# A change to a kernel

A Trainium2 kernel in raw Bass. Each change is traced through the code before it is run; then its result is given, and at the end why.

## The inputs

From the reference program:

~~~python
D_MODEL = 1024
BATCH = 1
SEQ = 256
DEPTH = 2
ATTN_HEAD_DIM = 64
ATTN_HEADS = D_MODEL // (2 * ATTN_HEAD_DIM)
ATTN_WIDTH = ATTN_HEADS * 2 * ATTN_HEAD_DIM
Q_BLOCK = 128
NUM_BUCKETS = 32
MAX_EXACT = NUM_BUCKETS // 2
MAX_DISTANCE = 128
SSD_D_INNER = 2 * D_MODEL
SSD_HEAD_DIM = 64
SSD_HEADS = SSD_D_INNER // SSD_HEAD_DIM
SSD_GROUPS = 4
SSD_D_STATE = 128
SSD_CONV = 4
SSD_CHUNK = 128
SSD_CONV_DIM = SSD_D_INNER + 2 * SSD_GROUPS * SSD_D_STATE
SSD_IN_DIM = 2 * SSD_D_INNER + 2 * SSD_GROUPS * SSD_D_STATE + SSD_HEADS
FFN_DIM = D_MODEL * 7 // 2
N_EXPERTS = 8
TOP_K = 2
NORM_EPS = 1e-6
kernel_name = "hybrid_diffattn_ssd_moe"
_drawn_inputs = setup_inputs
def setup_inputs(seed: int = 0) -> dict:
    key = jax.random.key(seed)
    ks = iter(jax.random.split(key, 40))
    n_even = (DEPTH + 1) // 2
    n_odd = DEPTH // 2
    def nrm(shape, scale):
        return jax.random.normal(next(ks), shape, jnp.float32) * scale
    def gain(shape):
        return 1.0 + nrm(shape, 0.02)
    dt0 = jnp.exp(jax.random.uniform(next(ks), (n_odd, SSD_HEADS), jnp.float32)
                  * (math.log(0.1) - math.log(0.001)) + math.log(0.001))
    dt_bias = dt0 + jnp.log(-jnp.expm1(-dt0))
    a_log = jnp.log(jax.random.uniform(next(ks), (n_odd, SSD_HEADS), jnp.float32, minval=1.0, maxval=16.0))
    return {
        "x": nrm((BATCH, SEQ, D_MODEL), 1.0),
        "rel_bias": nrm((NUM_BUCKETS, ATTN_HEADS), 0.5),
        "norm_mix": gain((DEPTH, D_MODEL)),
        "norm_ffn": gain((DEPTH, D_MODEL)),
        "attn_w_in": nrm((n_even, D_MODEL, 3 * ATTN_WIDTH), D_MODEL ** -0.5),
        "attn_q_gain": gain((n_even, ATTN_HEAD_DIM)),
        "attn_k_gain": gain((n_even, ATTN_HEAD_DIM)),
        "attn_lambda": nrm((n_even, 4, ATTN_HEAD_DIM), 0.1),
        "attn_subln": gain((n_even, 2 * ATTN_HEAD_DIM)),
        "attn_w_out": nrm((n_even, ATTN_WIDTH, D_MODEL), ATTN_WIDTH ** -0.5),
        "ffn_w_gate": nrm((n_even, D_MODEL, FFN_DIM), D_MODEL ** -0.5),
        "ffn_w_up": nrm((n_even, D_MODEL, FFN_DIM), D_MODEL ** -0.5),
        "ffn_w_down": nrm((n_even, FFN_DIM, D_MODEL), FFN_DIM ** -0.5),
        "ssd_w_in": nrm((n_odd, D_MODEL, SSD_IN_DIM), D_MODEL ** -0.5),
        "ssd_conv_w": nrm((n_odd, SSD_CONV, SSD_CONV_DIM), SSD_CONV ** -0.5),
        "ssd_conv_b": nrm((n_odd, SSD_CONV_DIM), 0.02),
        "ssd_dt_bias": dt_bias,
        "ssd_a_log": a_log,
        "ssd_d": gain((n_odd, SSD_HEADS)),
        "ssd_norm": gain((n_odd, SSD_D_INNER)),
        "ssd_w_out": nrm((n_odd, SSD_D_INNER, D_MODEL), SSD_D_INNER ** -0.5),
        "moe_router": nrm((n_odd, D_MODEL, N_EXPERTS), D_MODEL ** -0.5),
        "moe_w_gate": nrm((n_odd, N_EXPERTS, D_MODEL, FFN_DIM), D_MODEL ** -0.5),
        "moe_w_up": nrm((n_odd, N_EXPERTS, D_MODEL, FFN_DIM), D_MODEL ** -0.5),
        "moe_w_down": nrm((n_odd, N_EXPERTS, FFN_DIM, D_MODEL), FFN_DIM ** -0.5),
    }
def setup_inputs(seed=0):
    import zlib
    import numpy as np
    out = dict(_drawn_inputs(seed))
    spreads = {}
    factors = {}
    for name, (base, spread) in spreads.items():
        noise = np.random.default_rng([zlib.crc32(name.encode()), seed]).standard_normal(out[name].shape)
        drawn = base * np.exp(spread * noise) if base else spread * noise
        out[name] = __import__('jax').numpy.asarray(drawn.astype(out[name].dtype))
    for name, factor in factors.items():
        out[name] = (out[name] * factor).astype(out[name].dtype)
    return out
~~~

## The kernel

This version passes the check below. Parts that the changes do not touch are left out, as marked.

~~~python
import math
from contextlib import ExitStack
import numpy as np
import concourse.bass as bass
from concourse import mybir
F32 = mybir.dt.float32
F32R = mybir.dt.float32r
I32 = mybir.dt.int32
ALU = mybir.AluOpType
ACT = mybir.ActivationFunctionType
AX_X = mybir.AxisListType.X
P = 128
D = 1024
KD = D // P
T = 256
TT = T // P
# ... lines 17 to 21 left out
GROUPS = 4
NSTATE = 128
SH = 32
HPG = SH // GROUPS
# ... lines 26 to 38 left out
SLOT = 4096
# ... lines 40 to 47 left out
NORM_MIX, NORM_FFN, CONV_B, SSD_NORM, SUBLN, Q_GAIN, K_GAIN = 0, 16, 32, 56, 72, 73, 74
# ... lines 49 to 85 left out
class Chain:
    def __init__(self, eng, sem):
        self.eng, self.sem, self.n = eng, sem, 0
    def link(self, ins):
        self.n += 1
        ins.then_inc(self.sem, 1)
        self.eng.wait_ge(self.sem, self.n)
class Banks:
# ... lines 94 to 97 left out
    def plan(self, name, bank, tile=None):
        self.at[name] = (bank, self.count[bank], self.fulls[bank], tile)
        self.count[bank] += 1
        self.fulls[bank] += tile is None
    def claim(self, pe, name):
        b, k = self.at[name][:2]
        if k:
            pe.wait_ge(self.free[b], k)
    def finish(self, ins, name):
        assert self.at[name][3] is None
        ins.then_inc(self.full[self.at[name][0]], 1)
    def ready(self, eng, name):
        b, _, k, tile = self.at[name]
        if tile:
            self.tile_end(eng, tile)
        else:
            eng.wait_ge(self.full[b], k + 1)
    def release(self, ins, name):
        ins.then_inc(self.free[self.at[name][0]], 1)
    def released(self, eng, name):
        b, k = self.at[name][:2]
        eng.wait_ge(self.free[b], k + 1)
# ... lines 120 to 154 left out
def hybrid_trunk(nc, x, rel_bias, norm_mix, norm_ffn, attn_w_in, attn_q_gain, attn_k_gain, attn_lambda,
# ... lines 156 to 165 left out
    with ExitStack() as ctx:
        def sb(name, shape, dt=F32):
            return ctx.enter_context(nc.sbuf_tensor(name, shape, dt))
        def sem(name):
            return ctx.enter_context(nc.semaphore(name))
# ... lines 171 to 179 left out
        tables = sb("tables", [P, 768])
# ... lines 181 to 187 left out
        h2 = act_parts(0, 2, KD, T)
        in2 = [act_parts(at, 2, 4, T) for at in (4096, 0, 2048)]
        hTg = act_parts(2048, 2, KD, SLOTS)
        ehidT = act_parts(2048 + 1536, 2, 2, 4, SLOTS)
        HEAD = KD * T
        SLOT_AT = 4 * HEAD
        mem = sb("mem", [P, SLOT_AT + RING * SLOT])
        xT = mem[:, 0:HEAD].rearrange("p (k t) -> p k t", k=KD)
        hT = mem[:, HEAD:2 * HEAD].rearrange("p (k t) -> p k t", k=KD)
# ... lines 197 to 200 left out
        def carve(spec, region, at, end):
            got = []
            for shape in spec:
                n = int(np.prod(shape))
                v = region[:, at:at + n]
                if len(shape) > 1:
                    names = " ".join("abc"[:len(shape)])
                    v = v.rearrange(f"p ({names}) -> p {names}", **{"abc"[i]: s for i, s in enumerate(shape)})
                got.append(v)
                at += n
            assert at <= end, (at, end)
            return got
        LAYER = (mem, 2 * HEAD, SLOT_AT + 3 * SLOT)
        qT, kT, V, oT, bias, A, L, lam_in, st, sqb, rq = carve(
            [(HEADS, T), (HEADS, T), (TT, D), (HEADS, T), (HEADS, T), (2, 384), (2, 2 * 384), (4 * HD,), (2, 16),
# ... lines 216 to 224 stand in the diff
        hankel = slot_mem(3)[:, TT * D:SLOT].rearrange("p (h t) -> p h t", h=HEADS)
        AT = slot_mem(3)[:, 0:HEADS * 384].rearrange("p (h n) -> p h n", h=HEADS)
# ... lines 227 to 232 stand in the diff
        lg, oh, tw, rj, cj, router = carve(
            [(TT, E), (4, TT * E), (12, TT * E), (TT, JOBS + 1), (TT, JOBS + 1), (KD, E)], tables, 0, 768)
        next_token, this_token = flag[0:SLOTS, 2:3], flag[0:SLOTS, 3:4]
        next_weight, this_weight = small[0:SLOTS, 41:42], small[0:SLOTS, 42:43]
        dense_in_slot = [sum(1 for n in range(1, ND) if DENSE_SLOT[n % DENSE_RING] == s) for s in range(RING)]
        def weights_landed(eng, n, q):
            slot = DENSE_SLOT[n % DENSE_RING]
# ... lines 240 to 251 left out
        def C(name, n=P):
            a, b = CONSTS[name]
            return cst[0:n, a:b]
        bank = [ctx.enter_context(nc.psum_tensor(f"bank{b}", [P, 512], F32)) for b in range(8)]
# ... lines 256 to 261 left out
        B = Banks(full, free, dense_tile_end)
        DENSE_NORM = {("attn_out", 1): 1, ("ffn_down", NC_F - 1): 2}
        CONV_TILES = [("ssd_b", 0), ("ssd_c", 0)] + [("ssd_x", t) for t in range(4)]
        B.plan("mix", 2)
        for i in range(4):
            B.plan(("x", i), 4 + i)
        B.plan("rowsB", 4), B.plan("rowsA", 5), B.plan("dcol", 6), B.plan("ubias", 7)
        B.plan(("ms", 0), 6)
        for at in range(28):
            if at == BIAS_AT:
                for i in range(4):
                    B.plan(("bias", i), 4 + i % 2)
            if at in QK_MEAN_AT:
                for hf in range(2):
                    B.plan(("qk_ms", 2 * QK_MEAN_AT[at] + hf), 6 + hf)
            if at in SCORES_AT:
                for m in range(2):
                    B.plan(("s", SCORES_AT[at], m), 4 + m)
            if at in TURN_AT:
                B.plan(("at", TURN_AT[at]), 6)
            if at in VALUES_AT:
                B.plan(("o", VALUES_AT[at]), VALUES_BANK[VALUES_AT[at]])
            if at in O_MEAN_AT:
                B.plan(("o_ms", O_MEAN_AT[at]), 6)
            if at % 4 == 0 and at < 24:
                t = at // 4
                for hf in range(2):
                    if t < 4:
                        B.plan(("qk", 2 * t + hf), 2 * (t % 2) + hf, ("attn_k" if t % 2 else "attn_q", t // 2))
                    else:
                        B.plan(("v", 2 * t - 8 + hf), 2 * (t % 2) + hf, ("attn_v", t - 4))
        for b in range(4):
            B.plan(("attn_acc", b), b, ("attn_out", 1) if b == 3 else None)
        B.plan(("ms", 1), 0)
        for c in range(NC_F):
            for hf in range(2):
                B.plan(("g", c, hf), 4 + hf, ("ffn_gate", c)), B.plan(("u", c, hf), 6 + hf, ("ffn_up", c))
        for b in range(4):
            B.plan(("ffn_acc", b), b, ("ffn_down", NC_F - 1) if b == 3 else None)
        B.plan(("ms", 2), 0), B.plan("dt", 1), B.plan("acs", 2)
        for i in range(12):
            B.plan(("conv", i), 4 + i % 4, CONV_TILES[i // 2])
        for g in range(GROUPS):
            B.plan(("xn", g, 0), 1), B.plan(("cb", g), 0), B.plan(("xn", g, 1), 2)
# ... lines 306 to 314 stand in the diff
        for b in range(4):
            B.plan(("ssd_acc", b), b, ("ssd_out", 3) if b == 3 else None)
        B.plan(("ms", 3), 4)
        for i in range(4):
            B.plan(("xnat", i), i)
        for i in range(4):
            B.plan(("hnat", i), 4 + i)
        B.plan("logits", 0), B.plan("rank", 1), B.plan("list0", 7)
        dense_uses = list(B.count)
        J = Banks(full, free, None)
        for c in range(NC_F):
            J.plan(("g", c), c % 2), J.plan(("hidT", c), 6)
        J.plan(("gather", 0), 1), J.plan(("gather", 1), 3)
        J.plan("list", 7)
# ... lines 329 to 369 left out
        taps_done = sem("taps_done")
        z_scaled = sem("z_scaled")
        rstd_ready = sem("rstd_ready")
        h_ready = sem("h_ready")
        qk_sq, qk_rstd = sem("qk_sq"), sem("qk_rstd")
        lam_dot, lam_exp, lam_ready = sem("lam_dot"), sem("lam_exp"), sem("lam_ready")
        logit_ready, p_ready, attn_ready = sem("logit_ready"), sem("p_ready"), sem("attn_ready")
        o_sq, o_rstd, o_ready, o_hi, o_lo = sem("o_sq"), sem("o_rstd"), sem("o_ready"), sem("o_hi"), sem("o_lo")
# ... lines 378 to 385 stand in the diff
        place_ready = sem("place_ready")
        list_ready, this_ready = sem("list_ready"), sem("this_ready")
        in_h_rows, in_hrow = sem("in_h_rows"), sem("in_hrow")
        summed = sem("summed")
        hg_hi = sem("hg_hi")
        hid_hi = sem("hid_hi")
        hid_ready = sem("hid_ready")
# ... lines 393 to 408 left out
        def view(kind, s):
            by_rows = kind.endswith("out") or kind.endswith("down")
            return slot_mem(s).rearrange("p (k n) -> p k n", k=4 if by_rows else KD)
        def expert_source(kind, c, e):
            if kind == "down":
                w = moe_w_down.rearrange("o e (c k p) n -> (o e) c p k n", k=4, p=P)
                return w[bass.ds(e, 1), c].rearrange("a p k n -> (a p) k n")
            w = (moe_w_gate if kind == "gate" else moe_w_up).rearrange("o e (k p) n -> (o e) p k n", p=P)
            return w[bass.ds(e, 1), :, :, 512 * c:512 * (c + 1)].rearrange("a p k n -> (a p) k n")
# ... lines 418 to 424 left out
        def _(sp):
# ... lines 426 to 439 left out
            sp.dma_start(small[0:SH, 16:17], ssd_d[0].rearrange("(n a) -> n a", a=1)).then_inc(in_misc, 16)
            sp.dma_start(relb[0:BUCKETS, :], rel_bias).then_inc(in_misc, 16)
            sp.dma_start(onehot[:, :], hot).then_inc(in_misc, 16)
            sp.dma_start(lam_in, attn_lambda.rearrange("o a d -> o (a d)").broadcast_to([P, 4 * HD])).then_inc(in_lam, 16)
# ... lines 444 to 450 left out
            def job_tiles(e, job, first):
                for m, (kind, c) in enumerate(ET):
# ... lines 453 to 455 left out
                    elif slot == 3:
                        B.ready(sp, ("y_ms", GROUPS - 1))
                    elif slot < 3:
                        sp.wait_ge(y_ready, GROUPS)
# ... lines 460 to 472 left out
        def _(pool):
            B.released(pool, "ubias")
            pool.dma_start(scratch[:, 0:NDIST], ubias[:, :]).then_inc(in_scratch, 16)
            pool.wait_ge(in_scratch, 16)
            pool.dma_start(hankel[:, :, :],
                           bass.AP(scratch.tensor, 0, [[1, P], [512, HEADS], [1, T]])).then_inc(in_hankel, 16)
            B.released(pool, ("attn_acc", 3))
            pool.dma_start(wdt[:, :, :], W_IN[:, 2 * DI + 2 * GROUPS * NSTATE:]
                           .rearrange("(k p) n -> p k n", p=P)).then_inc(in_dt, 16)
            pool.dma_start(alog[:, 0, :], ssd_a_log[0:1, :].broadcast_to([P, SH])).then_inc(in_dt, 16)
            pool.dma_start(alog[:, 1, :], ssd_dt_bias[0:1, :].broadcast_to([P, SH])).then_inc(in_dt, 16)
            pool.dma_start(router[:, :, :], moe_router[0].rearrange("(k p) n -> p k n", p=P)).then_inc(in_router, 16)
            pool.wait_ge(in_dt, 48)
            nc.gpsimd.tensor_tensor(wdt[:, :, :], wdt[:, :, :],
                                    colB[:, NORM_MIX + KD:NORM_MIX + 2 * KD].unsqueeze(2).broadcast_to([P, KD, SH]),
                                    ALU.mult).then_inc(wdt_ready, 1)
            for c in range(NC_F):
                for hf in range(2):
                    pool.wait_ge(gate_silu_done, 2 * c + hf + 1)
                    s_ = sg[:, 2 * (c % 2) + hf, :].rearrange("p (a t) -> p a t", a=2)
                    nc.gpsimd.tensor_tensor(s_, s_, rstd[:, 0:T].unsqueeze(1).broadcast_to([P, 2, T]),
                                            ALU.mult).then_inc(gate_scaled, 1)
            def scale_z(g):
                for hf in range(2):
                    B.released(pool, ("z", g, hf))
# ... lines 498 to 503 stand in the diff
                if g >= 2:
                    B.ready(pool, ("state", g - 2))
                nc.gpsimd.tensor_tensor(xw[:, g % 2, :].rearrange("p (h d) -> p h d", d=HD),
                                        xd[:, g % 2, 0:512].rearrange("p (h d) -> p h d", d=HD),
                                        w0[:, g * HPG:(g + 1) * HPG].unsqueeze(2).broadcast_to([P, HPG, HD]),
                                        ALU.mult).then_inc(xw_ready, 1)
# ... lines 510 to 516 stand in the diff
                                            ALU.mult).then_inc(ce_ready, 1)
            scale_z(GROUPS - 1)
            for i in range(4):
                B.released(pool, ("hnat", i))
            pool.dma_start(h_rows.rearrange("(a p) n -> p a n", p=P), hnat[:, :, :]).then_inc(in_h_rows, 16)
            for i in range(4):
                B.released(pool, ("xnat", i))
            pool.dma_start(out[0].rearrange("(a p) n -> p a n", p=P), xnat[:, :, :]).then_inc(summed, 16)
            pool.wait_ge(in_h_rows, 16)
            pool.wait_ge(summed, 16)
            def add_rows(job):
# ... lines 528 to 530 left out
                pool.indirect_dma_start(out[0], bass.IndirectOffsetOnAxis(this_token, 0), ynat[0:SLOTS, :], None,
                                        compute_op=ALU.add).then_inc(summed, 16)
            def fetch_rows(job):
# ... lines 534 to 536 left out
                pool.indirect_dma_start(hrow[0:SLOTS, :], None, h_rows, bass.IndirectOffsetOnAxis(next_token, 0))\
# ... lines 538 to 556 left out
        def _(pe):
            def mm(o, lhsT, rhs, start, stop, shared=False):
                return nc.tensor.matmul(o, lhsT, rhs, start=start, stop=stop, skip_group_check=shared)
# ... lines 560 to 564 left out
            def three(o, w, a, start, stop, shared=True):
                (w_h, w_l), (a_h, a_l) = w, a
                mm(o, w_h, a_h, start, False, shared)
                mm(o, w_h, a_l, False, False, shared)
                return mm(o, w_l, a_h, False, stop, shared)
            pe.wait_ge(in_ident, 16)
            pe.wait_ge(in_mix, 16)
            B.finish(nc.tensor.transpose(bank[2][:, 0:16], rows[0:16, 1, :], cst[0:16, 0:16]), "mix")
            pe.wait_ge(in_x, 16)
            for i in range(4):
                B.claim(pe, ("x", i))
# ... lines 576 to 630 left out
            def attention(at):
# ... lines 632 to 673 left out
                if at in VALUES_AT:
                    b = VALUES_AT[at]
                    B.claim(pe, ("o", b))
                    for tt in range(TT):
                        B.released(pe, ("v", 2 * (b // 2) + tt))
                    for h in (2 * b, 2 * b + 1):
                        B.released(pe, ("at", h))
                        o = bank[VALUES_BANK[b]][:, (h % 2) * T:(h % 2 + 1) * T]
                        mm(o, V[:, 0, h * P:(h + 1) * P], AT[:, h, 0:T], True, False)
                        last = mm(o[:, P:T], V[:, 1, h * P:(h + 1) * P], AT[:, h, T:T + P], False, True)
                    B.finish(last, ("o", b))
                if at in O_MEAN_AT:
                    b = O_MEAN_AT[at]
                    B.claim(pe, ("o_ms", b))
                    pe.wait_ge(o_sq, b + 1)
                    B.finish(mm(bank[6][:, :], C("mean_v"), hT[:, 2 * b:2 * b + 2, :], True, True), ("o_ms", b))
            for t in range(6):
                tile = DT[t]
                for q in range(4):
                    attention(4 * t + q)
                    if q == 0:
                        for i in (2 * t, 2 * t + 1):
                            B.claim(pe, ("qk", i) if t < 4 else ("v", i - 8))
                    if t < 4:
                        project(tile, (2 * (t % 2), 2 * (t % 2) + 1), q, 0 if t == 0 else None)
                    else:
                        for j in range(2):
                            w = parts(tile, q, j)
                            k = 2 * q + j
                            for tt in range(TT):
                                a_h, a_l = (h2[:, part, k, tt * P:(tt + 1) * P] for part in range(2))
                                o = bank[2 * (t % 2) + tt][:, :]
                                mm(o, a_h, w[0], k == 0, False)
                                mm(o, a_l, w[0], False, False)
                                last = mm(o, a_h, w[1], False, k == KD - 1)
# ... lines 709 to 711 left out
            for tile in DT[DENSE[("ffn_gate", 0)]:DENSE[("ffn_down", NC_F - 1)] + 1]:
# ... lines 713 to 715 left out
                else:
                    b0 = 4 if kind == "ffn_gate" else 6
                    for hf in range(2):
                        B.claim(pe, (kind[4], c, hf))
# ... lines 720 to 723 left out
            def step_products():
                pe.wait_ge(wdt_ready, 1)
                B.claim(pe, "dt")
                for b in range(4):
                    B.released(pe, ("ffn_acc", b))
                for tt in range(TT):
                    for k in range(KD):
                        last = mm(bank[1][:, tt * SH:(tt + 1) * SH], xT[:, k, tt * P:(tt + 1) * P], wdt[:, k, :],
                                  k == 0, k == KD - 1)
                B.finish(last, "dt")
            def decay_products():
                B.claim(pe, "acs")
# ... lines 736 to 741 stand in the diff
                for c in range(TT):
                    B.claim(pe, ("xn", g, c))
                    for b in range(4):
                        last = nc.tensor.transpose(bank[1 + c][:, b * P:(b + 1) * P],
                                                   xsT[:, 4 * g + b, c * P:(c + 1) * P], C("ident"))
                    B.finish(last, ("xn", g, c))
                    if c == 0:
                        B.claim(pe, ("cb", g))
                        for cc in range(TT):
                            mm(bank[0][:, cc * P:(cc + 1) * P], BT[:, g, cc * P:(cc + 1) * P],
                               CT[:, g, cc * P:(cc + 1) * P], True, True)
                        B.finish(nc.tensor.transpose(bank[0][:, T:T + P], BT[:, g, 0:P], C("ident")), ("cb", g))
            for t, tile in enumerate(CONV_TILES):
# ... lines 755 to 757 left out
                for hf in range(2):
                    B.claim(pe, ("conv", 2 * t + hf))
# ... lines 760 to 766 left out
                    project(tile, banks, q, 2 if t == 0 else None)
            for g in range(GROUPS):
                if g:
                    group_inputs(g)
                for hf in range(2):
                    B.claim(pe, ("z", g, hf))
                for q in range(2):
                    project(("ssd_z", g), (0, 3), q)
# ... lines 775 to 788 stand in the diff
                B.released(pe, ("state", g))
                for half in range(2):
                    B.claim(pe, ("y", g, half))
                    pe.wait_ge(m_ready, 4 * g + 2 * half + 2)
                    pe.wait_ge(ce_ready, 2 * g + half + 1)
                    for q in range(4):
                        o = bank[1 + half][HD * (q % 2):HD * (q % 2 + 1), (q // 2) * T:(q // 2 + 1) * T]
                        ch = (4 * half + q) * HD
                        mm(o[:, 0:P], xd[:, g % 2, ch:ch + HD], dec[:, 2 * half, q * P:(q + 1) * P], True, True)
                        mm(o[:, P:T], xd[:, g % 2, 512 + ch:512 + ch + HD], dec[:, 2 * half + 1, q * P:(q + 1) * P],
                           True, False)
                        last = mm(o[:, P:T], stS[:, g % 2, ch:ch + HD], eC[:, half, q * P:(q + 1) * P], False, True)
                    B.finish(last, ("y", g, half))
            for g in range(GROUPS):
                B.claim(pe, ("y_ms", g))
                pe.wait_ge(y_sq, g + 1)
                for b in range(4):
                    last = mm(bank[4 + g][:, 0:T], C("mean_g"), zr[:, 4 * g + b, :], b == 0, b == 3)
                B.finish(last, ("y_ms", g))
            for g in range(GROUPS):
                down("ssd_acc", ("ssd_out", g), g == 0, g == 3)
            mean_square(3)
            for i in range(4):
                tt, half = i // 2, i % 2
                B.claim(pe, ("xnat", i))
                for b in range(4):
                    last = nc.tensor.transpose(bank[i][:, b * P:(b + 1) * P], xT[:, 4 * half + b, tt * P:(tt + 1) * P],
                                               C("ident"))
                B.finish(last, ("xnat", i))
            pe.wait_ge(in_router, 16)
            B.claim(pe, "logits")
            for k in range(KD):
                pe.wait_ge(h_ready, k + 1)
                for tt in range(TT):
                    last = mm(bank[0][:, tt * E:(tt + 1) * E], hT[:, k, tt * P:(tt + 1) * P], router[:, k, :],
                              k == 0 and tt == 0, k == KD - 1 and tt == TT - 1, True)
            B.finish(last, "logits")
            for i in range(4):
                tt, half = i // 2, i % 2
                B.claim(pe, ("hnat", i))
                for b in range(4):
                    last = nc.tensor.transpose(bank[4 + i][:, b * P:(b + 1) * P],
                                               hT[:, 4 * half + b, tt * P:(tt + 1) * P], C("ident"))
                B.finish(last, ("hnat", i))
            B.claim(pe, "rank")
            pe.wait_ge(sel_ready, 1)
            sel = oh[:, 2, :]
            mm(bank[1][:, 0:E], C("before"), sel[:, 0:E], True, True)
            mm(bank[1][:, E:2 * E], C("ones"), sel[:, 0:E], True, False)
            mm(bank[1][:, E:2 * E], C("before"), sel[:, E:2 * E], False, True)
            mm(bank[1][:, 2 * E:3 * E], C("ones"), sel[:, 0:E], True, False)
            B.finish(mm(bank[1][:, 2 * E:3 * E], C("ones"), sel[:, E:2 * E], False, True), "rank")
# ... lines 841 to 932 left out
        def _(act):
            chain = Chain(act, act_step)
            fn = nc.scalar.activation
# ... lines 936 to 948 left out
            def squares(n):
                for b in range(4):
                    B.released(act, (SUMMED[n], b))
                    fn(hT[:, 2 * b:2 * b + 2, :], xT[:, 2 * b:2 * b + 2, :], ACT.Square).then_inc(sq_ready, 1)
            def token_rms(n, width):
# ... lines 954 to 958 left out
                fn(rstd[:, 0:width], rstd[:, 0:width], ACT.Exp, scale=-0.5).then_inc(rstd_ready, 1)
# ... lines 960 to 980 left out
            def attention(at):
                if at in SQUARES_AT:
                    for hf in range(2):
# ... lines 984 to 987 left out
                        fn(sqb[:, hf, :].rearrange("p (a t) -> p a t", a=2), qk_at(i), ACT.Square).then_inc(qk_sq, 1)
# ... lines 989 to 994 left out
                if at in QK_MEAN_AT:
                    for hf in range(2):
# ... lines 997 to 1002 left out
                        fn(rq[:, hf, :], rq[:, hf, :], ACT.Exp, scale=-0.5).then_inc(qk_rstd, 1)
                if at in TURN_AT:
                    h = TURN_AT[at]
                    B.ready(act, ("at", h))
                    B.release(nc.scalar.copy(AT[:, h, :], bank[6][:, 0:384]), ("at", h))
                if at in SCORES_AT:
                    h = SCORES_AT[at]
                    act.wait_ge(logit_ready, h + 1)
                    for m in range(2):
                        for qb in range(2):
                            a, n = m * 384 + qb * P, P + qb * P
                            j = 2 * m + qb
                            last = fn(L[:, h % 2, a:a + n], L[:, h % 2, a:a + n], ACT.Exp,
                                      bias=st[:, h % 2, 4 + j:5 + j], accum_out=st[:, h % 2, 8 + j:9 + j])
                    last.then_inc(p_ready, 1)
                if at in VALUES_AT:
                    b = VALUES_AT[at]
                    B.ready(act, ("o", b))
                    fn(hT[:, 2 * b:2 * b + 2, :], bank[VALUES_BANK[b]][:, :], ACT.Square).then_inc(o_sq, 1)
                if at in O_MEAN_AT:
                    b = O_MEAN_AT[at]
                    B.ready(act, ("o_ms", b))
                    B.release(fn(hT[:, 2 * b:2 * b + 2, :], bank[6][:, :], ACT.Ln, bias=C("eps")), ("o_ms", b))
                    B.released(act, ("o_ms", b))
                    fn(hT[:, 2 * b:2 * b + 2, :], hT[:, 2 * b:2 * b + 2, :], ACT.Exp, scale=-0.5).then_inc(o_rstd, 1)
# ... lines 1028 to 1032 left out
            def silu_gate(c):
                for hf in range(2):
                    B.released(act, ("g", c, hf))
                    fn(sg[:, 2 * (c % 2) + hf, :], sg[:, 2 * (c % 2) + hf, :], ACT.Silu).then_inc(gate_silu_done, 1)
            def hidden_hi(c):
                for hf in range(2):
                    B.released(act, ("u", c, hf))
# ... lines 1040 to 1042 left out
            def conv_first_tap(t, halves):
                for i in halves:
                    B.released(act, ("conv", i))
                    if i >= 2:
                        act.wait_ge(conv_out, i - 1)
                    for j in range(2):
                        blk = conv_block(i) + j
                        last = fn(cvb[:, i % 2, j * T:(j + 1) * T], xr[:, i % 2, j * T:(j + 1) * T], ACT.Identity,
                                  bias=colB[:, CONV_B + blk:CONV_B + blk + 1], scale=colA[:, 72 + blk:73 + blk])
                    last.then_inc(conv_first, 1)
            def conv_silu(k):
                act.wait_ge(taps_done, k + 1)
                dest = BT if k < 2 else CT if k < 4 else xsT
                at = 2 * k - (0 if k < 2 else 4 if k < 4 else 8)
                fn(dest[:, at:at + 2, :], cvb[:, k % 2, :], ACT.Silu).then_inc(conv_out, 1)
            def ssd_decays():
                act.wait_ge(in_dt, 48)
                fn(alog[:, 0, :], alog[:, 0, :], ACT.Exp).then_inc(a_exp, 1)
                act.wait_ge(sp_abs, 1)
                chain.link(fn(dta[:, :, :], dta[:, :, :], ACT.Exp, scale=-1.0))
                fn(dta[:, :, :], dta[:, :, :], ACT.Ln, bias=C("one")).then_inc(sp_ln, 1)
            def core(g):
                B.ready(act, ("state", g))
                if g >= 2:
# ... lines 1067 to 1082 stand in the diff
                    at = 4 * g + 2 * hf
                    B.release(nc.scalar.copy(zr[:, at:at + 2, :], bank[3 * hf][:, :]), ("z", g, hf))
            def gate_silu(groups):
                for g in groups:
                    act.wait_ge(z_scaled, 2 * g + 2)
                    fn(zr[:, 4 * g:4 * g + 4, :], zr[:, 4 * g:4 * g + 4, :], ACT.Silu).then_inc(z_silu, 1)
            def gated_squares(groups):
                for g in groups:
                    act.wait_ge(gated, g + 1)
                    fn(zr[:, 4 * g:4 * g + 4, :], xsT[:, 4 * g:4 * g + 4, :], ACT.Square).then_inc(y_sq, 1)
            def y_rms(g):
# ... lines 1094 to 1096 left out
                B.release(fn(rg[:, g % 2, :], bank[4 + g][:, 0:T], ACT.Ln, bias=C("eps")), ("y_ms", g))
                B.released(act, ("y_ms", g))
                fn(rg[:, g % 2, :], rg[:, g % 2, :], ACT.Exp, scale=-0.5).then_inc(y_rstd, 1)
            def y_hi(g):
# ... lines 1101 to 1103 left out
                input_hi(("ssd_out", g), xsT[:, 4 * g:4 * g + 4, :])
            def constant_columns():
                for name, dest, src in (("rowsB", colB[:, 16:ROWS_B], bank[4][:, 16:ROWS_B]),
# ... lines 1107 to 1110 left out
                    B.release(nc.scalar.copy(dest, src), name)
            B.ready(act, "mix")
            B.release(nc.scalar.copy(colB[:, 0:16], bank[2][:, 0:16]), "mix")
            B.released(act, "mix")
# ... lines 1115 to 1117 left out
            for n, (kind, t) in enumerate(DT):
# ... lines 1119 to 1137 left out
                if before in CONV_TILES:
                    i = CONV_TILES.index(before)
                    if i == 2:
                        act.wait_ge(w0_arg, 1)
                        fn(w0, w0, ACT.Exp).then_inc(w0_ready, 1)
# ... lines 1143 to 1185 left out
                if n == 0:
                    act.wait_ge(lam_dot, 2)
                    fn(small[:, 22:24], small[:, 20:22], ACT.Exp).then_inc(lam_exp, 1)
# ... lines 1189 to 1210 left out
            fn(tw[:, 1, 0:TT], tw[:, 0, 0:TT], ACT.Exp).then_inc(top_exp, 1)
# ... lines 1212 to 1223 left out
            def job_body(job):
# ... lines 1225 to 1238 left out
                for tile in ET:
                    kind, c = tile
                    split(tile)
                    if kind == "up":
# ... lines 1243 to 1245 left out
                        fn(esg[0:SLOTS, c % 2, :], bank[c % 2][0:SLOTS, :], ACT.Silu).then_inc(free[c % 2], 1)
# ... lines 1247 to 1257 left out
        def _(dve):
            chain = Chain(dve, dve_step)
            link = chain.link
            V_ = nc.vector
            tt_, ts_, stt = V_.tensor_tensor, V_.tensor_scalar, V_.scalar_tensor_tensor
# ... lines 1263 to 1265 left out
            def bias_and_skip_tables():
                dve.wait_ge(in_const, 16)
                dve.wait_ge(in_misc, 16 * N_MISC)
                V_.memset(relb[BUCKETS:BUCKETS + 1, :], MASKED).then_inc(relb_set, 1)
                ts_(small[0:SH, 0:16], C("pair_of", SH), small[0:SH, 16:17], None, ALU.mult).then_inc(relb_set, 1)
# ... lines 1271 to 1310 left out
            def split(n, q):
# ... lines 1312 to 1320 left out
                tt_(lo, quarter(w, q), hi.bitcast(F32), ALU.subtract).then_inc(w_lo, 1)
            def input_lo(tile, src):
                place, i = row_input(tile)
                dve.wait_ge(in_hi, i + 1)
                tt_(place[:, 1], src, place[:, 0].bitcast(F32), ALU.subtract).then_inc(in_lo, 1)
            def lam():
                dve.wait_ge(lam_exp, 1)
                link(tt_(small[:, 24:25], small[:, 23:24], small[:, 22:23], ALU.subtract))
                ts_(small[:, 24:25], small[:, 24:25], -LAMBDA_INIT, None, ALU.add).then_inc(lam_ready, 1)
            def attention(at):
# ... lines 1331 to 1346 left out
                if at in SCORES_AT:
# ... lines 1348 to 1366 left out
                    ts_(s[:, 4:8], s[:, 0:4], -1.0, None, ALU.mult).then_inc(logit_ready, 1)
                if at in WEIGHTS_AT:
# ... lines 1369 to 1373 left out
                    link(V_.reciprocal(s[:, 8:12], s[:, 8:12]))
                    link(ts_(s[:, 12:14], s[:, 10:12], small[:, 24:25], None, ALU.mult))
                    for qb in range(2):
                        a, n = qb * P, P + qb * P
                        last = ts_(A[:, h % 2, a:a + n], L[:, h % 2, a:a + n], s[:, 8 + qb:9 + qb], None, ALU.mult)
                    link(last)
                    for qb in range(2):
                        a, n = qb * P, P + qb * P
                        last = stt(out=A[:, h % 2, a:a + n], in0=L[:, h % 2, 384 + a:384 + a + n],
# ... lines 1383 to 1385 left out
                if at in O_SCALE_AT:
# ... lines 1387 to 1390 left out
                    B.release(stt(out=oT[:, pair, :],
                                  in0=bank[VALUES_BANK[b]][:, :].rearrange("p (a t) -> p a t", a=2),
                                  scalar=small[:, 26:27], in1=hT[:, pair, :], op0=ALU.mult, op1=ALU.mult), ("o", b))
                    B.released(dve, ("o", b))
                    V_.tensor_copy(small[:, 31:32], small[:, 24:25]).then_inc(o_ready, 1)
                    dve.wait_ge(o_hi, b + 1)
                    place = in2[b - b % 2][:, :, 2 * (b % 2):2 * (b % 2) + 2, :]
                    tt_(place[:, 1], oT[:, pair, :], place[:, 0].bitcast(F32), ALU.subtract).then_inc(o_lo, 1)
            def gate_scale(c):
                dve.wait_ge(rstd_ready, 2)
                for hf in range(2):
                    B.ready(dve, ("g", c, hf))
                    B.release(per_token(two(sg[:, 2 * (c % 2) + hf, :]), two(bank[4 + hf][:, :])), ("g", c, hf))
            def hidden(c):
                for hf in range(2):
# ... lines 1406 to 1409 left out
                    B.release(tt_(hid[:, c % 2, 2 * hf:2 * hf + 2, :],
# ... lines 1411 to 1414 left out
            def step_sizes():
# ... lines 1416 to 1418 left out
                for c in range(TT):
                    last = stt(out=dtv[:, c, :], in0=bank[1][:, c * SH:(c + 1) * SH], scalar=rstd[:, T + c:T + c + 1],
                               in1=alog[:, 1, :], op0=ALU.mult, op1=ALU.add)
                B.release(last, "dt")
                B.released(dve, "dt")
                stt(out=dta[:, :, :], in0=dtv[:, :, :], scalar=-1.0, in1=dtv[:, :, :], op0=ALU.mult,
                    op1=ALU.max).then_inc(sp_abs, 1)
                dve.wait_ge(sp_ln, 1)
                link(stt(out=dtv[:, :, :], in0=dtv[:, :, :], scalar=0.0, in1=dta[:, :, :], op0=ALU.max, op1=ALU.add))
                dve.wait_ge(a_exp, 1)
                stt(out=da[:, :, :], in0=dtv[:, :, :], scalar=-1.0,
                    in1=alog[:, 0, :].unsqueeze(1).broadcast_to([P, TT, SH]), op0=ALU.mult,
                    op1=ALU.mult).then_inc(da_ready, 1)
            def decay_sums():
# ... lines 1433 to 1438 stand in the diff
                dve.wait_ge(rstd_ready, 3)
                B.ready(dve, ("conv", i))
                if i >= 2:
                    dve.wait_ge(taps_done, i - 1)
                B.release(per_token(two(xr[:, i % 2, :]), two(bank[4 + i % 4][:, :])), ("conv", i))
            def conv_taps(i):
                dve.wait_ge(conv_first, i + 1)
                for tap in range(3):
                    sh = 3 - tap
                    for j in range(2):
                        blk = conv_block(i) + j
                        o = cvb[:, i % 2, j * T + sh:(j + 1) * T]
                        last = stt(out=o, in0=xr[:, i % 2, j * T:(j + 1) * T - sh],
                                   scalar=colA[:, 24 * tap + blk:24 * tap + blk + 1], in1=o, op0=ALU.mult, op1=ALU.add)
                    if tap < 2:
                        link(last)
                last.then_inc(taps_done, 1)
            def core_inputs(g):
                for c in range(TT):
# ... lines 1458 to 1460 left out
                    B.release(tt_(xd[:, g % 2, c * 512:(c + 1) * 512].rearrange("p (h d) -> p h d", d=HD),
                                  bank[1 + c][:, :].rearrange("p (h d) -> p h d", d=HD),
                                  dtv[:, c, g * HPG:(g + 1) * HPG].unsqueeze(2).broadcast_to([P, HPG, HD]), ALU.mult),
                              ("xn", g, c))
                    if c == 0:
                        B.ready(dve, ("cb", g))
                        if g >= 2:
                            B.ready(dve, ("state", g - 2))
                        tt_(cbm[:, g % 2, :].rearrange("p (c l) -> p c l", l=P),
                            bank[0][:, 0:T].rearrange("p (c l) -> p c l", l=P),
                            C("upto").unsqueeze(1).broadcast_to([P, TT, P]), ALU.mult).then_inc(cbm_ready, 1)
                        B.release(V_.tensor_copy(Bn[:, g % 2, :], bank[0][:, T:T + P]), ("cb", g))
            def core(g):
# ... lines 1474 to 1492 stand in the diff
                        dve.wait_ge(dec_ready, 4 * g + 2 * half + c + 1)
                        o = dec[:, 2 * half + c, :].rearrange("p (h l) -> p h l", l=P)
                        tt_(o, o, cbm[:, g % 2, c * P:(c + 1) * P].unsqueeze(1).broadcast_to([P, 4, P]),
                            ALU.mult).then_inc(m_ready, 1)
            def skip(g):
                for half in range(2):
                    B.ready(dve, ("y", g, half))
                    for j in range(2):
                        blk = 4 * g + 2 * half + j
                        last = stt(out=xsT[:, blk, :], in0=xsT[:, blk, :], scalar=dcol[:, blk:blk + 1],
                                   in1=bank[1 + half][:, j * T:(j + 1) * T], op0=ALU.mult, op1=ALU.add)
                    B.release(last, ("y", g, half))
            def gate(groups):
                for g in groups:
                    dve.wait_ge(z_silu, g + 1)
                    for half in range(2):
                        B.released(dve, ("y", g, half))
                    tt_(xsT[:, 4 * g:4 * g + 4, :], xsT[:, 4 * g:4 * g + 4, :], zr[:, 4 * g:4 * g + 4, :],
                        ALU.mult).then_inc(gated, 1)
            def ssd_norm_groups():
                for g in range(GROUPS):
                    dve.wait_ge(y_rstd, g + 1)
                    for b in range(4):
                        blk = 4 * g + b
                        last = stt(out=xsT[:, blk, :], in0=xsT[:, blk, :],
                                   scalar=colB[:, SSD_NORM + blk:SSD_NORM + blk + 1], in1=rg[:, g % 2, :],
# ... lines 1519 to 1522 left out
            def y_lo(g):
                input_lo(("ssd_out", g), xsT[:, 4 * g:4 * g + 4, :])
# ... lines 1525 to 1629 left out
            tt_(tw[:, 0, 0:TT], m2, m1, ALU.subtract).then_inc(top_diff, 1)
            tt_(sel, oh1, oh2, ALU.add).then_inc(sel_ready, 1)
# ... lines 1632 to 1645 left out
            V_.tensor_copy(flag[:, 1:2], flag[:, 0:1]).then_inc(flag_ready, 1)
# ... lines 1647 to 1673 left out
            V_.tensor_copy(cj[:, :, 0:1], C("token").unsqueeze(2)).then_inc(table_ready, 1)
            V_.memset(this_weight, 0.0).then_inc(this_ready, 1)
# ... lines 1676 to 1679 left out
            V_.tensor_copy(small[:, 31:32], small[:, 24:25]).then_inc(list_ready, 1)
            def gathered(job):
                for half in range(2):
# ... lines 1683 to 1686 left out
                    tt_(o[:, 1], bank[b][:, 0:4 * SLOTS].rearrange("p (k n) -> p k n", k=4), o[:, 0].bitcast(F32),
                        ALU.subtract).then_inc(free[b], 1)
            def take_list(job):
# ... lines 1690 to 1692 left out
                V_.tensor_copy(this_weight, next_weight).then_inc(this_ready, 1)
            def next_list(job):
# ... lines 1695 to 1697 left out
                V_.tensor_copy(next_weight, bank[7][0:SLOTS, bass.ds(job + 2, 1)]).then_inc(free[7], 1)
                job_released(dve, "list", job)
                V_.tensor_copy(small[:, 31:32], small[:, 24:25]).then_inc(list_ready, 1)
            def job_body(job):
                def split(tile):
                    w = expert_landed(dve, tile, job)
                    for q in range(4):
# ... lines 1705 to 1712 left out
                        tt_(lo, quarter(w, q), hi.bitcast(F32), ALU.subtract).then_inc(w_lo, 1)
# ... lines 1714 to 1720 left out
                def hidden_lo(c):
                    dve.wait_ge(hid_hi, job * NC_F + (c + 1))
                    tt_(ehidT[:, c % 2, 1, :, :], bank[6][:, 0:4 * SLOTS].rearrange("p (k n) -> p k n", k=4),
                        ehidT[:, c % 2, 0, :, :].bitcast(F32), ALU.subtract).then_inc(free[6], 1)
# ... lines 1725 to 1761 left out
~~~

## The check

Each version is built for the chip and then run in the instruction-level simulator with its race detector on. The run must end, and the outputs must be finite and agree with the reference within bounds. A version can fail by a data race, a semaphore race, a deadlock, NaN or inf, wrong values, a read of memory that it has not written, or a refusal by the build. The simulator fills memory that was never written with NaN and refuses most reads of bytes that still belong to an earlier tile.

## Change 1, to the kernel above

~~~diff
--- before.py
+++ after.py
@@ -216,9 +216,13 @@
              (2, 512), (2, 512)], *LAYER)
         hid, sg = carve([(2, 4 * T), (4, 512)], *LAYER)
         hid = hid.rearrange("p b (f t) -> p b f t", f=4)
-        (xsT, BT, CT, xd, xw, Bn, cbm, stS, dec, eC, cvb, wdt, dtv, dta, da, acs, w0, alog, rg) = carve(
+        (xsT, BT, CT, xd, xw, Bn, cbm, stS, dec, eC, cvb, wdt, dtv, dta, da, acs, w0, alog, rg,
+         minus_acs) = carve(
             [(16, T), (4, T), (4, T), (2, 2 * 512), (2, 512), (2, P), (2, 2 * P), (2, 512), (4, 512), (2, 512),
-             (2, 512), (KD, SH), (TT, SH), (TT, SH), (TT, SH), (TT, SH), (SH,), (2, SH), (2, T)], *LAYER)
+             (2, 512), (KD, SH), (TT, SH), (TT, SH), (TT, SH), (TT, SH), (SH,), (2, SH), (2, T), (TT, SH)],
+            *LAYER)
+        acs_rows = tables[0:SH, 448:448 + T]
+        sums = hT.rearrange("p h t -> p (h t)").rearrange("p (h t) -> p h t", h=HPG)
         zr = slot_mem(3).rearrange("p (b t) -> p b t", b=16)
         xr = dec[:, 0:2, :]
         xin = slot_mem(3)[:, 0:TT * D].rearrange("p (a b) -> p a b", a=TT)
@@ -227,6 +231,7 @@
         onehot, ubias = tables[0:BUCKETS + 1, 0:NDIST], tables[0:HEADS, 384:384 + NDIST]
         scratch = nc.dram_tensor("bias_by_distance", (HEADS, 512), F32).ap()
         h_rows = nc.dram_tensor("h_rows", (T, D), F32).ap()
+        sums_by_head = nc.dram_tensor("sums_by_head", (SH, T), F32).ap()
         xnat, hnat = carve([(TT, D), (TT, D)], mem, 2 * HEAD, SLOT_AT)
         ehid, esg, Pm, ynat = carve([(512,), (2, 512), (TT, SLOTS), (D,)], mem, 0, 2 * HEAD)
         hrow = hnat[:, 0, :]
@@ -306,9 +311,6 @@
             B.plan(("z", g, 0), 0, ("ssd_z", g)), B.plan(("z", g, 1), 3, ("ssd_z", g))
             B.plan(("state", g), 1)
             for half in range(2):
-                for c in range(TT):
-                    B.plan(("ab", g, half, c), 4 + 2 * half + c)
-            for half in range(2):
                 B.plan(("y", g, half), 1 + half)
         for g in range(GROUPS):
             B.plan(("y_ms", g), 4 + g)
@@ -378,8 +380,10 @@
         sp_abs, sp_ln, a_exp, da_ready, w0_arg, w0_ready = (sem(n) for n in (
             "sp_abs", "sp_ln", "a_exp", "da_ready", "w0_arg", "w0_ready"))
         conv_first, conv_out = sem("conv_first"), sem("conv_out")
-        xw_ready, arg1_ready, dec_ready, m_ready, ce_ready = (sem(n) for n in (
-            "xw_ready", "arg1_ready", "dec_ready", "m_ready", "ce_ready"))
+        xw_ready, arg_ready, dec_ready, m_ready, ce_ready = (sem(n) for n in (
+            "xw_ready", "arg_ready", "dec_ready", "m_ready", "ce_ready"))
+        rows_of_sums, in_sums_by_head, ec_exp = (sem(n) for n in ("rows_of_sums", "in_sums_by_head", "ec_exp"))
+        in_sums = [sem(f"in_sums{half}") for half in range(2)]
         cbm_ready = sem("cbm_ready")
         z_silu, gated, y_sq, y_rstd, y_ready = (sem(n) for n in ("z_silu", "gated", "y_sq", "y_rstd", "y_ready"))
         top_diff, top_exp, sel_ready, flag_ready = (sem(n) for n in ("top_diff", "top_exp", "sel_ready", "flag_ready"))
@@ -498,6 +502,17 @@
                     z_ = zr[:, 4 * g + 2 * hf:4 * g + 2 * hf + 2, :]
                     nc.gpsimd.tensor_tensor(z_, z_, rstd[:, 0:T].unsqueeze(1).broadcast_to([P, 2, T]),
                                             ALU.mult).then_inc(z_scaled, 1)
+            def fetch_sums(g, half):
+                if g:
+                    pool.wait_ge(ec_exp, 2 * (g - 1) + half + 1)
+                pool.dma_start(sums[:, 4 * half:4 * half + 4, :],
+                               bass.AP(sums_by_head.tensor, (g * HPG + 4 * half) * T, [[0, P], [1, 4 * T]]))\
+                    .then_inc(in_sums[half], 16)
+            pool.wait_ge(rows_of_sums, 1)
+            pool.dma_start(sums_by_head, acs_rows).then_inc(in_sums_by_head, 16)
+            pool.wait_ge(in_sums_by_head, 16)
+            for half in range(2):
+                fetch_sums(0, half)
             pool.wait_ge(w0_ready, 1)
             for g in range(GROUPS):
                 B.released(pool, ("xn", g, 0))
@@ -510,7 +525,10 @@
                 if g:
                     scale_z(g - 1)
                 for half in range(2):
-                    B.released(pool, ("ab", g, half, 1))
+                    pool.wait_ge(ec_exp, 2 * g + half + 1)
+                    if g + 1 < GROUPS:
+                        pool.wait_ge(arg_ready, 4 * g + 2 * half + 2)
+                        fetch_sums(g + 1, half)
                     nc.gpsimd.tensor_tensor(eC[:, half, :].rearrange("p (h l) -> p h l", l=P),
                                             eC[:, half, :].rearrange("p (h l) -> p h l", l=P),
                                             CT[:, g, P:T].unsqueeze(1).broadcast_to([P, 4, P]),
@@ -736,6 +754,7 @@
                 pe.wait_ge(da_ready, 1)
                 for c in range(TT):
                     mm(bank[2][:, c * SH:(c + 1) * SH], C("upto"), da[:, c, :], True, True)
+                    mm(bank[2][0:SH, P + c * P:P + (c + 1) * P], da[:, c, :], C("upto"), True, True)
                 B.finish(mm(bank[2][:, 64:64 + SH], C("ones"), da[:, 0, :], True, True), "acs")
             def group_inputs(g):
                 pe.wait_ge(conv_out, 4 + 2 * g + 2)
@@ -775,14 +794,6 @@
                 B.claim(pe, ("state", g))
                 pe.wait_ge(xw_ready, g + 1)
                 B.finish(mm(bank[1][:, :], Bn[:, g % 2, :], xw[:, g % 2, :], True, True), ("state", g))
-                for half in range(2):
-                    for c in range(TT):
-                        B.claim(pe, ("ab", g, half, c))
-                        for q in range(4):
-                            h = g * HPG + 4 * half + q
-                            last = mm(bank[4 + 2 * half + c][:, q * P:(q + 1) * P],
-                                      da[:, c, h:h + 1].broadcast_to([P, P]), C("upto"), True, True)
-                        B.finish(last, ("ab", g, half, c))
                 for q in range(2, 4):
                     project(("ssd_z", g), (0, 3), q)
                 B.released(pe, ("xn", g, 1))
@@ -1067,16 +1078,18 @@
                     B.ready(act, ("y", g - 2, 1))
                 B.release(nc.scalar.copy(stS[:, g % 2, :], bank[1][:, :]), ("state", g))
                 for half in range(2):
-                    for c in range(TT):
-                        if c == 0:
-                            B.released(act, ("ab", g, half, 0))
-                        else:
-                            act.wait_ge(arg1_ready, 2 * g + half + 1)
-                        fn(dec[:, 2 * half + c, :], dec[:, 2 * half + c, :], ACT.Exp).then_inc(dec_ready, 1)
-                    B.ready(act, ("ab", g, half, 1))
+                    act.wait_ge(in_sums[half], 16 * (g + 1))
                     if g:
                         B.ready(act, ("y", g - 1, half))
-                    B.release(fn(eC[:, half, :], bank[4 + 2 * half + 1][:, :], ACT.Exp), ("ab", g, half, 1))
+                    fn(eC[:, half, :].rearrange("p (h l) -> p h l", l=P), sums[:, 4 * half:4 * half + 4, P:T],
+                       ACT.Exp).then_inc(ec_exp, 1)
+                    for c in range(TT):
+                        act.wait_ge(arg_ready, 4 * g + 2 * half + c + 1)
+                        for q in range(4):
+                            h = g * HPG + 4 * half + q
+                            o = dec[:, 2 * half + c, q * P:(q + 1) * P]
+                            last = fn(o, o, ACT.Exp, bias=minus_acs[:, c, h:h + 1])
+                        last.then_inc(dec_ready, 1)
             def copy_z(g):
                 for hf in range(2):
                     B.ready(act, ("z", g, hf))
@@ -1433,6 +1446,8 @@
                 B.ready(dve, "acs")
                 link(V_.tensor_copy(acs[:, :, :], bank[2][:, 0:TT * SH].rearrange("p (c h) -> p c h", c=TT)))
                 link(tt_(w0, bank[2][:, 64:64 + SH], acs[:, 0, :], ALU.subtract))
+                V_.tensor_copy(acs_rows, bank[2][0:SH, P:P + T]).then_inc(rows_of_sums, 1)
+                link(ts_(minus_acs[:, :, :], acs[:, :, :], -1.0, None, ALU.mult))
                 B.release(V_.tensor_copy(small[:, 30:31], small[:, 24:25]), "acs")
                 V_.tensor_copy(small[:, 31:32], small[:, 24:25]).then_inc(w0_arg, 1)
             def conv_scale(i):
@@ -1474,19 +1489,14 @@
                 if g == 0:
                     dve.wait_ge(taps_done, 12)
                 for half in range(2):
+                    dve.wait_ge(in_sums[half], 16 * (g + 1))
+                    if g:
+                        B.ready(dve, ("y", g - 1, half))
                     for c in range(TT):
-                        B.ready(dve, ("ab", g, half, c))
-                        if g and c == 0:
-                            B.ready(dve, ("y", g - 1, half))
-                        for q in range(4):
-                            h = g * HPG + 4 * half + q
-                            last = ts_(dec[:, 2 * half + c, q * P:(q + 1) * P],
-                                       bank[4 + 2 * half + c][:, q * P:(q + 1) * P], acs[:, c, h:h + 1], 0.0,
-                                       ALU.subtract, ALU.min)
-                        if c == 0:
-                            B.release(last, ("ab", g, half, 0))
-                        else:
-                            last.then_inc(arg1_ready, 1)
+                        h = g * HPG + 4 * half
+                        tt_(dec[:, 2 * half + c, :].rearrange("p (h l) -> p h l", l=P),
+                            sums[:, 4 * half:4 * half + 4, c * P:(c + 1) * P],
+                            acs[:, c, h:h + 4].unsqueeze(2).broadcast_to([P, 4, P]), ALU.min).then_inc(arg_ready, 1)
                 dve.wait_ge(cbm_ready, g + 1)
                 for half in range(2):
                     for c in range(TT):
~~~

### Trace

1. Hunks in order.
- Carve: adds `minus_acs` (TT, SH). `acs_rows` views `tables[0:32, 448:704]`; `sums` views `hT` as (8, 256).
- DRAM: `sums_by_head` (32, 256).
- Plan: the `ab` uses of banks 4-7 go.
- Semaphores: `arg1_ready` becomes `arg_ready`; `rows_of_sums`, `in_sums_by_head`, `ec_exp` and two `in_sums` are added.
- Pool: `fetch_sums`, the store to DRAM, new waits before `ce`.
- PE: extra matmuls into `bank[2][0:SH, 128:384]`; the `ab` matmuls go.
- ScalarE: `core` takes `eC` from `sums`, and its exps on `dec` take bias `minus_acs`.
- VectorE: `decay_sums` writes `acs_rows` and `minus_acs`; `core` uses `min`.

2. Space in LAYER. The limits are 4096 and 8192 + 3·4096 = 20480, so 16384 columns. The list: xsT 4096, BT 1024, CT 1024, xd 2048 (8192); xw 1024, Bn 256, cbm 512, stS 1024 (11008); dec 2048, eC 1024, cvb 1024 (15104); wdt 256, dtv, dta, da, acs 64 each (15616); w0 32, alog 64, rg 512 (16224); minus_acs 64 gives 16288. The `assert at <= end` holds with 96 columns to spare, or 384 bytes per partition.

3. Does `acs_rows` overlap live data in `tables`? The router DMA is issued before and read after. Its carve starts after 16 + 64 + 192 = 272 columns plus 4·(JOBS+1), and takes 64. It reaches 448 only if JOBS+1 exceeds 28. JOBS is left out. `hTg` spans 1536 columns as (2, 8, SLOTS), which suggests SLOTS = 96; 512 token choices over 8 experts then need about 13 jobs, ending router near 392. `ubias` rows 0-7 do overlap from 448 on. Pool waits `in_scratch` after reading `ubias`, then issues `wdt_ready`, which PE awaits before "dt"; VectorE's `decay_sums` follows "dt" through `da_ready` and "acs". The old reads are closed.

4. PE products. `mm(bank[2][0:SH, P + c*P:...], da[:, c, :], C("upto"), True, True)` has K = 128, M = 32, N = 128. It fills columns 128-255 and 256-383, apart from 0-63 and 64-95. Each `start` clears has_written bits for the bank, not data, and nothing here accumulates. Element [h, l] is the sum over k of da[k, h]·upto[k, l], the value the removed broadcast matmul put on every partition. "acs" is finished on the last matmul; PE matmuls complete in order by the Trainium skill's tensor engine page.

5. VectorE `decay_sums`. `acs` is linked before `minus_acs` reads it. The copy to `acs_rows` increments `rows_of_sums`, and `minus_acs` is linked before "acs" is released. The bank 2 copy carries no release of its own, but a later instruction on VectorE does, after the link's wait; the queue is strict FIFO. Pool stores [32, 256] only after `rows_of_sums`, and waits `in_sums_by_head` 16 before reading DRAM back. The DMA-to-DMA order is therefore by a completion semaphore.

6. Is `hT` free when `fetch_sums(0, ...)` writes it? Squares for n = 2 are written by ScalarE and summed in place by VectorE, and PE reads the sum for ("ms", 2); `step_sizes` uses `rstd[:, T + c]`, made after that product, and `rows_of_sums` lies after it. The wait lines of `step_sizes` are left out, but its printed operand needs that result. The next printed writer, `squares(3)`, is later on ScalarE and waits for "ssd_acc", which needs all y groups.

7. The source of `fetch_sums` starts at (8g + 4·half)·256, partition step 0, then 1024 contiguous elements: 4 heads of 256 in order. For g = 3, half = 1 the start is 28·256 and the end 32·256, in bounds. The destination is [128, 4, 256] while the source is [128, 1024]. Could the build refuse that? Counts agree and the order is the same; the Trainium skill does not say whether ranks must match. This stays a residual risk.

8. Reuse of `sums`. At g = 0 both halves are fetched; ScalarE and VectorE wait `in_sums[half]` 16. Pool fetches g = 1, half 0 after `ec_exp` 1 and `arg_ready` 2, half 1 after `ec_exp` 2 and `arg_ready` 4. At g = 2, half 1: `ec_exp` 6, `arg_ready` 12, then wait value 64 for g = 3. VectorE increments four times per group in the order half 0 c 0, c 1, half 1 c 0, c 1, so each value means that half's two reads ended. Only one DMA per semaphore is in flight, and the next is issued only after both readers passed their wait, so no mixed increments meet one wait.

9. `dec` and `eC`. VectorE writes `dec[:, 2*half + c]` after `("y", g - 1, half)`, whose matmuls read it. At g = 0 `taps_done` 12 covers `xr`, and ScalarE's first tap precedes it. ScalarE writes `eC` after the same y wait; y itself waited `ce_ready`, so Pool's former multiply is finished. Pool multiplies after `ec_exp` 2g + half + 1. `dec_ready` keeps 4 per group on the last of four exps, matching 4g + 2·half + c + 1. `minus_acs` is linked on VectorE before any `arg_ready` that ScalarE waits for.

10. Values. Before: exp(min(s − a, 0)). Now min(s, a) then exp(x − a): equal, and never a positive exponent. `acs[:, c, h:h + 4]` with h = 8g + 4·half is the same four heads as `sums[:, 4*half:4*half+4]`. `eC` takes P:T, chunk 1, as bank 4 + 2·half + 1 did. Both inputs of the `min` start at partition 0, and the bias is a [128, 1] operand; all legal.

11. Removed `ab` waits and deadlock. Banks 4-7 go from conv straight to `y_ms`, and `plan` recounts both claims and fulls. The PE order otherwise stays. A cycle: can Pool's `arg_ready` wait at (g, half) need a `ce` not yet issued? VectorE there needs y(g−1, half), hence `ce_ready` 2(g−1) + half + 1, from Pool's previous trip. ScalarE's `core(g)` needs `in_sums` 16(g+1), issued in Pool's trip g−1 after `ec_exp` of that trip, which ScalarE emits before waiting on `arg_ready`. In the old code Pool already depended on VectorE's arguments through ScalarE's release. No cycle appears.

12. Weighing. No printed line breaks. The riskiest new access is the refill of `sums` in `hT`, closed by `pool.wait_ge(arg_ready, 4 * g + 2 * half + 2)` with `ec_exp`. Left open are the rank mismatch of step 7, JOBS and the semaphore total (net five more), none of which shows a fault. The forecast is a pass.

Verdict before the run: it passes the check (chance of passing: 84 in 100).

### Result

The version passed the check.

## Why change 1 passed

A near version failed with a semaphore race:

~~~text
SemaphoreRace: Activation (I-8452) waits for semaphore $185 in_sums >= 16, which can be met by Pool (I-556) (incremented it to 16) and also by Pool (I-557) (incremented it to 32): on hardware the wait may pass after either.
~~~

From that version to this one (the hunks that bear on the fault; 4 others are left out):

~~~diff
--- before.py
+++ after.py
@@ -381,8 +381,8 @@
             "sp_abs", "sp_ln", "a_exp", "da_ready", "w0_arg", "w0_ready"))
         conv_first, conv_out = sem("conv_first"), sem("conv_out")
-        xw_ready, dec_ready, m_ready, ce_ready = (sem(n) for n in (
-            "xw_ready", "dec_ready", "m_ready", "ce_ready"))
-        rows_of_sums, in_sums_by_head, in_sums, ec_exp = (sem(n) for n in (
-            "rows_of_sums", "in_sums_by_head", "in_sums", "ec_exp"))
+        xw_ready, arg_ready, dec_ready, m_ready, ce_ready = (sem(n) for n in (
+            "xw_ready", "arg_ready", "dec_ready", "m_ready", "ce_ready"))
+        rows_of_sums, in_sums_by_head, ec_exp = (sem(n) for n in ("rows_of_sums", "in_sums_by_head", "ec_exp"))
+        in_sums = [sem(f"in_sums{half}") for half in range(2)]
         cbm_ready = sem("cbm_ready")
         z_silu, gated, y_sq, y_rstd, y_ready = (sem(n) for n in ("z_silu", "gated", "y_sq", "y_rstd", "y_ready"))
@@ -508,5 +508,5 @@
                 pool.dma_start(sums[:, 4 * half:4 * half + 4, :],
                                bass.AP(sums_by_head.tensor, (g * HPG + 4 * half) * T, [[0, P], [1, 4 * T]]))\
-                    .then_inc(in_sums, 16)
+                    .then_inc(in_sums[half], 16)
             pool.wait_ge(rows_of_sums, 1)
             pool.dma_start(sums_by_head, acs_rows).then_inc(in_sums_by_head, 16)
@@ -1075,11 +1075,9 @@
             def core(g):
                 B.ready(act, ("state", g))
-                if g == 0:
-                    act.wait_ge(taps_done, 12)
                 if g >= 2:
                     B.ready(act, ("y", g - 2, 1))
                 B.release(nc.scalar.copy(stS[:, g % 2, :], bank[1][:, :]), ("state", g))
                 for half in range(2):
-                    act.wait_ge(in_sums, 16 * (2 * g + half + 1))
+                    act.wait_ge(in_sums[half], 16 * (g + 1))
                     if g:
                         B.ready(act, ("y", g - 1, half))
~~~

The riskiest point is `fetch_sums`, which issues both halves of g = 0 back to back with no wait between them, while ScalarE and VectorE need to know which half landed. `.then_inc(in_sums[half], 16)` and `wait_ge(in_sums[half], 16 * (g + 1))` keep it right. Each half has its own semaphore, and `fetch_sums(g + 1, half)` follows `ec_exp` 2g + half + 1 and `arg_ready` 4g + 2·half + 2. Both readers have therefore passed their wait on that semaphore before the next increment can come.

The near version used one `in_sums`, with waits of 16·(2g + half + 1). Its message says that the Activation wait for 16 can be met by I-556 or by I-557, both on Pool; likely the two halves of g = 0. That ambiguity is the rule in the message. The Trainium skill's page on DMA agrees: a transfer posts its 16 as separate engine completions, so with two in flight on one semaphore the second one's early completions can fill the first one's count.

The refill of `sums` is safe against the new VectorE reader because Pool waits on `arg_ready`, incremented by the `min` instructions that read `sums`. No run of a version with `in_sums[half]` but without that wait is shown.

On a chip. No chip run of this version is shown, and a pass in the simulator leaves that open.

The trace in hindsight. The forecast was right. Step 8 decided it: one DMA in flight per `in_sums[half]`, and a refill only after `ec_exp` and `arg_ready`; its values 2, 4, 6, 12 and 64 recount correctly. Step 11 is false where it says "which ScalarE emits before waiting on arg_ready": for half 1 of trip g − 1, ScalarE first waits for `arg_ready` 4(g−1) + 1 and 4(g−1) + 2. No cycle follows, since VectorE's half 0 arguments wait only for `in_sums[0]`, the earlier y and, at group 0, VectorE's own `taps_done`. Step 3's SLOTS and job count were guesses; step 6 rested partly on left-out waits. The pass settles, for the build and simulator, the shape doubt of step 7 and the JOBS and semaphore-count doubts of step 12.

To carry over. When a kernel issues two DMAs without a wait between them and consumers wait for each separately, check that each has its own semaphore, and that its next increment is ordered after every reader's wait on the previous one, or after the increments that this wait counts.
